# A change to a kernel

A Trainium2 kernel in raw Bass for eight cores. Each change is traced through the code before it is run; then its result is given, and at the end why.

## The inputs

From the reference program:

~~~python
D_MODEL = 2048
BATCH = 8
SEQ = 2048
DEPTH = 1
HEAD_DIM = 64
N_Q_HEADS = D_MODEL // HEAD_DIM
N_KV_HEADS = 4
GQA_GROUP = N_Q_HEADS // N_KV_HEADS
WINDOW = 128
GLA_HEADS = 4
GLA_DK = (D_MODEL // 2) // GLA_HEADS
GLA_DV = D_MODEL // GLA_HEADS
GLA_GATE_RANK = 16
GLA_GATE_NORMALIZER = 16.0
GLA_CHUNK = 64
FFN_HIDDEN = ((8 * D_MODEL // 3 + 255) // 256) * 256
RMS_EPS = 1e-6
MASK_VALUE = -1e30
IN_WIDTHS = (
    N_Q_HEADS * HEAD_DIM,
    N_KV_HEADS * HEAD_DIM,
    N_KV_HEADS * HEAD_DIM,
    GLA_HEADS * GLA_DK,
    GLA_HEADS * GLA_DK,
    GLA_HEADS * GLA_DV,
    GLA_GATE_RANK,
    GLA_HEADS * GLA_DV,
    D_MODEL,
    D_MODEL,
)
D_IN = sum(IN_WIDTHS)
kernel_name = "hybrid_swa_sink_gla_swiglu_block"
def setup_inputs(seed: int = 0) -> dict:
    key = jax.random.key(seed)
    ks = jax.random.split(key, 14)
    f32 = jnp.float32
    def normal(k, shape, scale):
        return jax.random.normal(k, shape, f32) * scale
    return {
        "x": jax.random.normal(ks[0], (BATCH, SEQ, D_MODEL), f32),
        "norm1_w": 1.0 + normal(ks[1], (DEPTH, D_MODEL), 0.02),
        "w_in": normal(ks[2], (DEPTH, D_MODEL, D_IN), D_MODEL ** -0.5),
        "gla_gate_w2": normal(ks[3], (DEPTH, GLA_GATE_RANK, GLA_HEADS * GLA_DK), GLA_GATE_RANK ** -0.5),
        "gla_gate_b": normal(ks[4], (DEPTH, GLA_HEADS * GLA_DK), 0.02),
        "attn_sinks": normal(ks[5], (DEPTH, N_Q_HEADS), 0.5),
        "gla_norm_w": 1.0 + normal(ks[6], (DEPTH, GLA_DV), 0.02),
        "w_out": normal(ks[7], (DEPTH, D_MODEL, D_MODEL), D_MODEL ** -0.5),
        "norm2_w": 1.0 + normal(ks[8], (DEPTH, D_MODEL), 0.02),
        "w_ffn_gate": normal(ks[9], (DEPTH, D_MODEL, FFN_HIDDEN), D_MODEL ** -0.5),
        "w_ffn_up": normal(ks[10], (DEPTH, D_MODEL, FFN_HIDDEN), D_MODEL ** -0.5),
        "w_ffn_down": normal(ks[11], (DEPTH, FFN_HIDDEN, D_MODEL), FFN_HIDDEN ** -0.5),
        "final_norm_w": 1.0 + normal(ks[12], (D_MODEL,), 0.02),
    }
~~~

## The kernel

This version passes the check below. Parts that the changes do not touch are left out, as marked.

~~~python
import numpy as np
import concourse.bass as bass
import concourse.mybir as mybir
from collections import deque
from concourse.bass_utils import run_bass_kernel_spmd
F32 = mybir.dt.float32
BF16 = mybir.dt.bfloat16
AF = mybir.ActivationFunctionType
ALU = mybir.AluOpType
AX = mybir.AxisListType
D = 2048
T = 2048
HT = 1024
NTL = HT // 128
KC = D // 128
FF = 5632
HC = FF // 128
DIN = 12816
O_AQ, O_AK, O_AV, O_GQ, O_GK, O_GV, O_GLR, O_GR, O_GA, O_GB = (
    0, 2048, 2304, 2560, 3584, 4608, 6656, 6672, 8720, 10768)
EPS = 1e-6
NEG = -30000.0
KB = 1024
CELLS = 8
PIECES = (8, 8, 7, 7, 7, 7)
POFF = (0, 8, 16, 23, 30, 37)
LAST = len(PIECES) - 1
FIRST = ([((O_AV, 256), (O_GLR, 16)), KC * 272], [((O_AK, 256),), KC * 256], [((O_AQ, 512),), KC * 512],
         [((O_GA, 512),), KC * 512])
class Signal:
    def __init__(self, nc, name, values, step=1):
        self.sem = nc.alloc_semaphore(name=name)
        self.name = name
        self.step = step
        self.n = 0
        self.values = values.setdefault(name, {})
        self.final = values["final"]
    def up(self, key):
        self.n += self.step
        assert not self.final or self.values[key] == self.n, (self.name, key)
        self.values[key] = self.n
        return self.sem, self.step
    def at(self, key):
        return self.values[key] if self.final else self.values.get(key, self.step)
class Queue:
    def __init__(self, engine):
        self.e = engine
        self.seen = {}
    def wait_ge(self, sig, key):
        v = sig.at(key)
        if self.seen.get(sig.name, 0) < v:
            self.e.wait_ge(sig.sem, v)
            self.seen[sig.name] = v
def sb(nc, name, off, shape, dt):
    n = 1
    for s in shape:
        n *= s
    flat = nc.alloc_sbuf_tensor_at(name, [128, n], dt, offset=off)[:, :]
    if len(shape) == 1:
        return flat
    if len(shape) == 2:
        return flat.rearrange("p (a b) -> p a b", a=shape[0])
    return flat.rearrange("p (a b c) -> p a b c", a=shape[0], b=shape[1])
NBIG, NUP, NDN = 30, HC, 4 * len(PIECES)
NHALF = NBIG + NUP + NDN
NLOADS = 2 * NHALF
def cells_of(i):
    half, n = divmod(i, NHALF)
    ring = 4 - 4 * half
    if n < NBIG:
        c = 2 * ((n + 2 * half) % 4)
        return c, c + 1
    if n < NBIG + NUP:
        return ring + (n - NBIG) % 4,
    return (ring + n - NBIG - NUP) % CELLS,
def turned_by_dma(h, t):
    return h < 3 or t < 4
def banks_of(u):
    return (0, 1, 2, 3) if u % 2 == 0 else (4, 5, 6, 7)
def make_plan():
    plan = []
    put = plan.append
# ... lines 83 to 85 left out
    def bank(pool, *freed):
        lst = pools[pool]
        b = lst[turn[pool] % len(lst)]
        turn[pool] += 1
        return b, hold(b, *freed)
    def hold(b, *freed):
        before, held[b] = held[b], freed
        return before
# ... lines 94 to 96 left out
    def load():
        i = count["load"]
        if i == NLOADS or any(cell_busy[c] for c in cells_of(i)):
            return False
        put(("load", i, sum([cell_freed[c] for c in cells_of(i)], ())))
        for c in cells_of(i):
            cell_busy[c] = True
        count["load"] = i + 1
        return True
    def take():
        i = count["take"]
        count["take"] = i + 1
        return i
    def done_with(i, key):
        free_cells(cells_of(i), key)
    def free_cells(cells, key):
        for c in cells:
            cell_busy[c], cell_freed[c] = False, (key,)
        while load():
            pass
    chain_q, side_q, par = deque(), deque(), []
    def step(q):
        while q:
            try:
                next(q[0])
                return
            except StopIteration:
                q.popleft()
    def step_all():
        for gen in list(par):
            try:
                next(gen)
            except StopIteration:
                par.remove(gen)
    def tick():
        step(chain_q)
        step(side_q)
        step_all()
    def drain_par():
        while par:
            step_all()
    def drain(q):
        while q:
            for _ in q.popleft():
                pass
    def spaced(gen):
        for _ in gen:
            yield
            yield
    def sleep(n):
        for _ in range(n):
            yield
    def turned(norm, half, t, qs):
        for q in qs:
            b, prev = bank("s", ("d_nm", ("x", norm, half, t, q)))
            put(("turn", norm, half, t, q, b, prev))
    def norm1_tile(t):
        put(("n1_sq", 0, t))
        yield
        put(("n1_sc", 0, t))
        yield
        turned(1, 0, t, range(2))
        yield
    def norm1_next():
        yield from sleep(24)
        ready = ()
        for tiles, after in (((0,), (2,)), ((1,), (3,)), ((2,), (4,)), ((3,), (5,)), ((4, 5), (6, 7)), ((6, 7), ())):
            for u in tiles:
                put(("n1_sq", 1, u))
                yield
            for u in ready:
                put(("x_mul", u))
            yield
            for u in tiles:
                put(("n1_sc", 1, u))
                yield
            for u in tiles:
                for q in range(4):
                    put(("x_turn", u, q))
                    yield
            yield from sleep(21 - 6 * len(tiles))
            for u in after:
                put(("x_load", 1, u))
            yield
            yield
            ready = tiles
        for u in ready:
            put(("x_mul", u))
        yield
    def norm2_tile(half, t):
        put(("n2_sc", half, t))
        yield
        turned(2, half, t, (0, 1))
        yield
    def glr_tile(half, t):
        yield
        yield
        b, prev = bank("s", ("a_pj", ("glr", half, t)))
        put(("glr", half, t, b, prev))
        yield
    def w2_split():
        for i in range(5):
            put(("w2", i))
            yield
            if i == 0:
                yield
    def attention(half):
        n = 32
        for i in range(n + 3):
            if 0 <= i - 3:
                put(("at_mask", half, i - 3))
            if 0 <= i - 1 < n:
                put(("at_sum", half, i - 1))
            if i < n:
                prev = sum([hold(b, ("d_at", ("sel", half, i))) for b in (3, 4, 5, 6)], ())
                put(("at_score", half, i, prev))
            yield
            if i < n:
                put(("at_exp", half, i))
            if 0 <= i - 3:
                prev = hold(7, ("d_at", ("out", half, i - 3)))
                put(("at_pv", half, i - 3, prev))
            if 0 <= i - 1 < n:
                put(("at_turn", half, i - 1))
            yield
    gate_bank = ["s"]
    def gates_pre(half, h, tb):
        for dk in range(2):
            key = (half, h, tb, dk)
            b, prev = bank(gate_bank[0], ("a_gt", ("l",) + key))
            put(("gt_mm", half, h, tb, dk, b, prev))
            yield
        put(("gt_log", half, h, tb))
        yield
        put(("gt_sub", half, h, tb))
        for dk in range(2):
            yield
            put(("gt_scan", half, h, tb, dk))
        yield
        put(("gt_mid", half, h, tb))
        yield
    def gates_side(half, h):
        yield from gates_pre(half, h, 0)
        put(("gt_eg", half, h, 0))
        put(("gt_ei", half, h, 0))
        yield
        yield from gates_pre(half, h, 1)
    def chain_pair(half, h, t0):
        def c1(t):
            ba, pa = bank("s", ("d_ch", ("am", half, h, t)))
            bk, pk = (None, None) if turned_by_dma(h, t) else bank("s", ("a_ch", ("kt", half, h, t)))
            put(("c1", half, h, t, ba, pa, bk, pk))
        def c2(t):
            bo, po = bank("s", ("d_ch", ("G", half, h, t)))
            b0, p0 = bank("s", ("d_ch", ("S", half, h, t, 0)))
            b1, p1 = bank("s", ("d_ch", ("S", half, h, t, 1)))
            put(("c2", half, h, t, bo, po, (b0, b1), (p0, p1)))
            if turned_by_dma(h, t):
                put(("G_turn", half, h, t))
        def c3(t):
            b, p = (None, None) if turned_by_dma(h, t) else bank("s", ("d_ch", ("mT", half, h, t)))
            put(("c3", half, h, t, b, p))
# ... lines 259 to 284 left out
        for tb in range(2):
# ... lines 286 to 299 left out
        def settle():
            drain(chain_q)
            gate_bank[0] = "s"
            if h == 0 and half == 0:
                put(("v_prev",))
            if h + 1 < 4:
                side_q.append(gates_side(half, h + 1))
            put(("s_init", half, h))
            put(("k_turn", half, h))
# ... lines 309 to 367 left out
        def classic(sub, tb):
            n = 2 * tb + sub
            bg, pg = bank("m", ("a_ff", ("s", half, n)))
            put(("fg", half, n, sub, tb, ig, bg, pg))
            tick()
            bu, pu = bank("m", ("d_ff", (half, sub, tb)))
            put(("fu", half, n, sub, tb, iu, bu, pu))
            if (sub, tb) == (1, 1):
                done_with(ig, ("p_ff", ("g", half, n)))
                done_with(iu, ("p_ff", ("u", half, n)))
            tick()
# ... lines 379 to 403 left out
        up = u % 2
# ... lines 405 to 410 left out
        def product(m, b, first):
            put(("prod", half, u, m, i, b, done[b] if first else (), first))
            if m % 2:
                tick()
        def w_sum(name):
            if u + 1 < NUP:
                put(("w_sum", half, u + 1, name))
# ... lines 418 to 438 left out
    def final_first(t):
        put(("f_sum", 0, t))
        for g in range(4):
            put(("f_ld", t, g))
            yield
        yield from sleep(2)
        for g in range(4):
            put(("f_sc", t, g))
            yield
            put(("f_st", t, g))
        yield from sleep(3)
    def scale_last():
        for g in range(3):
            put(("t_pre", g))
            yield
    def tail_last(t):
        put(("f_sum", 1, t))
        put(("t_last", t))
        yield
    def tail_tile(t):
        put(("f_sum", 1, t))
        yield
        put(("t_tile", t))
        if t in (0, 1):
            yield
            put(("t_ld", t + 2))
# ... lines 465 to 511 left out
    norm1 = [norm1_tile(t) for t in range(NTL)]
    def norm_step(t, n=1):
        if t < NTL:
            for _ in range(n):
                next(norm1[t])
# ... lines 517 to 521 left out
    for half in range(2):
# ... lines 523 to 525 left out
        iv, ik = take(), take()
        if half == 0:
            norm_step(0)
            norm_step(1)
            for _ in range(3):
                load()
            norm_step(0, 2)
            norm_step(1)
        for t in range(NTL):
            if half == 0:
                norm_step(t + 2)
                norm_step(t + 1)
                norm_step(t + 2)
            b, prev = bank("m", ("a_pj", ("v", half, t)))
            put(("v", half, t, iv, b, prev))
            par.append(glr_tile(half, t))
            tick()
        for tb in range(2):
            for kp in range(2):
                b, prev = bank("m", ("d_k", (1, half, tb, kp)), ("a_pj", ("k", 0, half, tb, kp)))
# ... lines 546 to 554 left out
        for kvh in range(4):
            iq, ig = take(), take()
            for tb in range(2):
# ... lines 558 to 562 left out
                    tick()
                for pr in range(4):
                    b, prev = bank("m", ("a_pj", ("g", half, kvh, tb, pr)))
                    put(("g", half, kvh, tb, pr, ig, b, prev))
                    if pr == 3 and tb == 1:
                        done_with(ig, ("p_pj", ("g", half, kvh, tb, pr)))
                    if (kvh, tb, pr) == (0, 0, 1):
                        chain_q.append(attention(half))
                    tick()
            if kvh == 1:
                gate_bank[0] = "m"
                side_q.append(spaced(gates_side(half, 0)))
        drain(side_q)
# ... lines 576 to 582 left out
def build_program(nc, values):
    def din(name, shape):
        return nc.dram_tensor(name, list(shape), F32, kind="ExternalInput").ap()
# ... lines 586 to 601 left out
    out = nc.dram_tensor("out", [T, D], F32, kind="ExternalOutput").ap()
    hd = nc.dram_tensor("hd", [T, D], F32, kind="Internal").ap()
    w2d = nc.dram_tensor("w2d", [96, 1024], BF16, kind="Internal").ap()
    sd = nc.dram_tensor("sd", [4, 128, 1024], F32, kind="Internal").ap()
# ... lines 606 to 612 left out
    def at(off, shape, dt):
        n = 4 if dt == F32 else 2
        for s in shape:
            n *= s
        assert off + n <= 212736, (off, shape)
        names[0] += 1
        return off, n, names[0], shape, dt
    def alloc(name, off, shape, dt):
        off, _, i, shape, dt = at(off, shape, dt)
        return sb(nc, "%s%d" % (name, i), base + off, shape, dt)
# ... lines 623 to 638 left out
    XO = C0 + 64 * KB
    X = alloc("X", XO, [KC, HT], BF16)
    MT = XO + 32 * KB
    mT = alloc("mT", MT, [KC, HT], BF16)
    M0 = MT + 32 * KB
# ... lines 644 to 646 left out
    kT = [alloc("kT", M0 + o_ * KB, [HT], BF16) for o_ in (44, 46, 36, 38)]
    vT = alloc("vT", M0 + 8 * KB, [NTL, 256], BF16)
    a_sel = alloc("a_sel", M0 + 12 * KB, [8, 128], F32)
    a_P = [alloc("a_P", M0 + o_ * KB, [8, 128], BF16) for o_ in (16, 18, 68)]
    a_q = [alloc("a_q", M0 + o_ * KB, [4, 512], BF16) for o_ in (40, 20)]
    a_sg = [alloc("a_sg", M0 + o_ * KB, [4, 512], BF16) for o_ in (32, 24)]
    a_tmp = [alloc("a_tmp", M0 + o_ * KB, [512], F32) for o_ in (28, 30)]
    a_pc = [alloc("a_pc", M0 + o_ * KB, [8, 128], BF16) for o_ in (0, 70)]
    a_pp = alloc("a_pp", M0 + 2 * KB, [8, 128], BF16)
    a_sm = [alloc("a_sm", M0 + 4 * KB + 256 * j, [2, 8], F32) for j in range(4)]
    a_sd = [alloc("a_sd", M0 + 5 * KB + 256 * j, [5, 8], F32) for j in range(4)]
    nsink = alloc("nsink", M0 + 6 * KB, [32], F32)
    Sst = [alloc("Sst", M0 + 4 * KB * j, [2, 512], F32) for j in range(2)]
    Sbf = [alloc("Sbf", M0 + 8 * KB + 2 * KB * j, [2, 512], BF16) for j in range(2)]
    g_v = [alloc("g_v", M0 + (12 + j) * KB, [512], BF16) for j in range(4)]
    g_rs = [alloc("g_rs", M0 + (16 + j) * KB, [512], BF16) for j in range(4)]
    g_tmp = [alloc("g_tmp", M0 + (20 + 2 * j) * KB, [512], F32) for j in range(2)]
    g_S2 = [alloc("g_S2", M0 + (24 + 2 * j) * KB, [512], F32) for j in range(2)]
# ... lines 665 to 693 left out
    xs = [dict([(n, alloc("xs", C0 + (32 * h + 8 + 8 * j) * KB, [8, 512], BF16)) for j, n in enumerate("ABC")],
               D=xq[0, 1], E=xq[1, 0]) for h in range(2)]
# ... lines 696 to 703 left out
    ps = [nc.alloc_psum_tensor("ps%d" % i, [128, 512], F32) for i in range(3)]
    psS = nc.alloc_psum_tensor("psS", [128, 4, 512], F32)
    ps += [psS[:, i, :] for i in range(4)]
    ps.append(nc.alloc_psum_tensor("ps7", [128, 512], F32))
    sview = psS[:, :, :].rearrange("p b (c k) -> p (b c) k", c=2)
    def turned8(b):
        return ps[b][:, :].bitcast(BF16).rearrange("p (a b) -> p a b", a=8)
    def turned_view(b):
        return ps[b][:, 0:256].bitcast(BF16).rearrange("p (a b) -> p a b", a=4)
    def flat(ap):
        return ap.rearrange("p a b -> p (a b)")
    def col(j):
        return stat[:, j:j + 1]
    def norm_cols(norm, t):
        j = {1: 0, 2: 24, "f": 48, "g": 72}[norm] + 3 * t
        return col(j), col(j + 1), col(j + 2)
    def xbuf(half, t):
        return xn0[t] if half == 0 else xnr[t % 2]
    def hview(half, t, g):
        r0 = half * HT + t * 128
        return hd[r0:r0 + 128, g * 512:(g + 1) * 512]
    def oview(half, t, g):
        r0 = half * HT + t * 128
        return out[r0:r0 + 128, g * 512:(g + 1) * 512]
# ... lines 728 to 733 left out
        for kvh in range(1, 4):
# ... lines 735 to 750 left out
    def weights(i):
        c = cells_of(i)
        return wsl[c[0] // 2] if len(c) == 2 else wcl[c[0]]
    def slot_cols(i, n):
        return weights(i)[:, 0:KC * n].rearrange("p (k c) -> p k c", k=KC)
    def w_quarter(i, r, c):
        return slot_cols(i, 256)[:, 8 * r:8 * r + 8, 128 * c:128 * c + 128]
    def w_extra(half, u, name):
        return wx[half][(3 * u + "ADE".index(name)) % 4]
    def ff_load(half, u):
        return half * NHALF + NBIG + u
    def sig(name, step=1):
        return Signal(nc, name, values, step)
    def dsig(name):
        return Signal(nc, name, values, 16)
    p_tr, p_pj, p_at, p_ch, p_wo, p_ff, p_dn = [sig(s) for s in (
        "p_tr", "p_pj", "p_at", "p_ch", "p_wo", "p_ff", "p_dn")]
    a_nm, a_pj, a_at, a_gt, a_gl, a_ch, a_wo, a_ff, a_dn, a_fin = [sig(s) for s in (
        "a_nm", "a_pj", "a_at", "a_gt", "a_gl", "a_ch", "a_wo", "a_ff", "a_dn", "a_fin")]
    d_c, d_nm, d_k, d_at, d_w2, d_gt, d_gl, d_ch, d_wo, d_ff, d_dn, d_fin, d_xs, d_ws = [sig(s) for s in (
        "d_c", "d_nm", "d_k", "d_at", "d_w2", "d_gt", "d_gl", "d_ch", "d_wo", "d_ff", "d_dn", "d_fin", "d_xs", "d_ws")]
    g_rs_, g_sp, g_sg, g_at, g_mi, g_gb, g_ch, g_ff, g_fin = [sig(s) for s in (
        "g_rs", "g_sp", "g_sg", "g_at", "g_mi", "g_gb", "g_ch", "g_ff", "g_fin")]
    l_c = [dsig("l_c%d" % i) for i in range(6)]
    l_x = [dsig("l_x%d" % i) for i in range(8)]
    l_xr = [dsig("l_xr%d" % i) for i in range(2)]
    l_w = [dsig("l_w%d" % i) for i in range(CELLS)]
    l_f = [dsig("l_f%d" % i) for i in range(4)]
    s_f = [dsig("s_f%d" % i) for i in range(4)]
    l_w2r, s_w2, l_w2, l_gn, l_fn = [dsig(s) for s in ("l_g2r", "s_g2", "l_g2", "l_gn", "l_fn")]
    x_at = [dsig("x_at%d" % i) for i in range(2)]
    x_kt = [dsig("x_kt%d" % i) for i in range(2)]
    x_G = [dsig("x_G%d" % i) for i in range(2)]
    x_n = [dsig("x_n%d" % i) for i in range(2)]
    l_S = [dsig("l_S%d" % i) for i in range(2)]
    s_S = [dsig("s_S%d" % i) for i in range(2)]
    l_h = [dsig("l_h%d" % i) for i in range(8)]
# ... lines 788 to 794 left out
    def tensor_program(pe):
        on = Queue(pe)
        def bank_free(prev):
            for s, key in prev:
                on.wait_ge(signals[s], key)
        def loaded(i):
            on.wait_ge(l_w[cells_of(i)[0]], (i, len(loads[i]) - 1))
        def group(o, lhs, rhs, n=KC):
            for k in range(n):
                ins = pe.matmul(o, lhsT=lhs(k), rhs=rhs(k), start=k == 0, stop=k == n - 1)
            return ins
        def turned4(tv, src, n=4):
            for j in range(n):
                ins = pe.transpose(out=tv[:, j, :], in_=src(j), identity=identb)
            return ins
        def feat(i, c0, tb, b, n=512):
            w = slot_cols(i, n)
            return group(ps[b][:, :], lambda k: w[:, k, c0:c0 + 128], lambda k: X[:, k, tb * 512:(tb + 1) * 512])
        def tok(i, n, t, b):
            w = slot_cols(i, n)
            return group(ps[b][:, 0:n], lambda k: X[:, k, t * 128:(t + 1) * 128], lambda k: w[:, k, 0:n])
        def x_block(norm, half, tb):
            for t in range(tb * 4, tb * 4 + 4):
                on.wait_ge(d_nm, ("x", norm, half, t, 1))
        for kind, *st in plan:
# ... lines 820 to 845 left out
            elif kind in ("q", "g"):
                half, kvh, tb, pr, i, b, prev = st
                loaded(i)
                bank_free(prev)
                feat(i, pr * 128, tb, b).then_inc(*p_pj.up((kind, half, kvh, tb, pr)))
            elif kind == "at_score":
                half, i, prev = st
# ... lines 853 to 860 left out
                for pr in range(4):
                    for hf in range(2):
                        hs = slice(hf * 64, hf * 64 + 64)
                        o = ps[3 + hf * 2 + pr // 2]
                        c0 = (pr % 2) * 256
                        q = a_q[tb][hs, pr, n * 128:(n + 1) * 128]
                        if gb > 0:
                            ins = pe.matmul(o[:, c0:c0 + 256], lhsT=q, rhs=kT[kvh][hs, (gb - 1) * 128:(gb + 1) * 128],
                                            start=True, stop=True)
                        else:
                            if half == 1:
                                pe.matmul(o[:, c0:c0 + 128], lhsT=q, rhs=kprev[hs, kvh, :], start=True, stop=True)
                            ins = pe.matmul(o[:, c0 + 128:c0 + 256], lhsT=q, rhs=kT[kvh][hs, 0:128], start=True,
                                            stop=True)
                ins.then_inc(*p_at.up(("score", half, i)))
            elif kind == "at_pv":
                half, i, prev = st
                kvh, tb, n = i // 8, i // 4 % 2, i % 4
                gb = tb * 4 + n
                on.wait_ge(d_at, ("mask", half, i))
                bank_free(prev)
                blocks = []
                if gb > 0:
                    blocks.append((vT[:, gb - 1, kvh * 64:(kvh + 1) * 64], a_pp))
                elif half == 1:
                    on.wait_ge(g_mi, "v_prev")
                    blocks.append((vprev[:, kvh, :], a_pp))
                blocks.append((vT[:, gb, kvh * 64:(kvh + 1) * 64], a_pc[i % 2]))
                for j, (v, p) in enumerate(blocks):
                    for hf in range(2):
                        ins = pe.matmul(ps[7][hf * 64:hf * 64 + 64, :], lhsT=v, rhs=p[:, hf * 4:hf * 4 + 4, :],
                                        start=j == 0, stop=j == len(blocks) - 1)
                ins.then_inc(*p_at.up(("pv", half, i)))
            elif kind == "gt_mm":
                half, h, tb, dk, b, prev = st
# ... lines 896 to 901 left out
                pe.matmul(ps[b][:, :], lhsT=w2S[0:96, h * 256 + dk * 128:h * 256 + (dk + 1) * 128],
                          rhs=glrS[0:96, tb * 512:(tb + 1) * 512], start=True, stop=True).then_inc(
                    *p_ch.up(("gt", half, h, tb, dk)))
            elif kind in ("gq", "gk"):
# ... lines 906 to 1008 left out
    def scalar_program(act):
        on = Queue(act)
        on.wait_ge(d_c, "pconst")
        act.activation(out=ssb[:, 0:1], in_=pconst[:, 0:1], func=AF.Square).then_inc(*a_nm.up("table"))
        for kind, *st in plan:
# ... lines 1014 to 1043 left out
            elif kind == "q":
                half, kvh, tb, pr, i, b, prev = st
                on.wait_ge(p_pj, ("q", half, kvh, tb, pr))
                act.copy(out=a_q[tb][:, pr, :], in_=ps[b][:, :]).then_inc(*a_pj.up(("q", half, kvh, tb, pr)))
            elif kind == "g":
                half, kvh, tb, pr, i, b, prev = st
                on.wait_ge(p_pj, ("g", half, kvh, tb, pr))
                if (kvh, tb, pr) >= (0, 0, 2):
                    before = (half, kvh, tb, pr - 2) if pr >= 2 else (half, kvh - (tb == 0), 1 - tb, pr + 2)
                    on.wait_ge(g_sg, before)
                act.activation(out=a_tmp[pr % 2], in_=ps[b][:, :], func=AF.Tanh, scale=0.5).then_inc(
                    *a_pj.up(("g", half, kvh, tb, pr)))
            elif kind == "at_score":
                half, i, prev = st
                on.wait_ge(p_at, ("score", half, i))
                if i > 0:
                    on.wait_ge(a_at, ("P", half, i - 1))
                if half == 0 and i % 8 == 0:
                    ins = act.activation(out=a_sel, in_=sview[:, :, 128:256], func=AF.Copy, scale=0.0, bias=NEG)
                else:
                    ins = act.activation(out=a_sel, in_=sview[:, :, 0:128], func=AF.Copy)
                ins.then_inc(*a_at.up(("sel", half, i)))
            elif kind == "at_exp":
                half, i = st
                on.wait_ge(d_at, ("neg", half, i))
                if i >= 3:
                    on.wait_ge(x_at[(i - 3) % 2], (half, i - 3))
                for h in range(8):
                    ins = act.activation(out=a_P[i % 3][:, h, :], in_=a_sel[:, h, :], func=AF.Exp, scale=0.125,
                                         bias=a_sm[i % 4][:, 1, h:h + 1])
                ins.then_inc(*a_at.up(("P", half, i)))
                on.wait_ge(d_at, ("sd", half, i))
                act.activation(out=a_sd[i % 4][:, 1, :], in_=a_sd[i % 4][:, 0, :], func=AF.Exp).then_inc(
                    *a_at.up(("sd", half, i)))
            elif kind == "gt_mm":
                half, h, tb, dk, b, prev = st
                on.wait_ge(d_gt, ("m", half, h, tb, dk))
                if (h, tb) > (0, 0):
                    on.wait_ge(d_gt, ("mid", half) + ((h, 0) if tb else (h - 1, 1)))
                    on.wait_ge(a_gt, ("c", half) + ((h, 0) if tb else (h - 1, 1)))
                act.activation(out=gl[:, dk, :], in_=ps[b][:, :], func=AF.Abs,
                               bias=gbias[:, h * 2 + dk:h * 2 + dk + 1]).then_inc(*a_gt.up(("l", half, h, tb, dk)))
            elif kind == "gt_log":
                half, h, tb = st
                on.wait_ge(a_gt, ("l", half, h, tb, 1))
                act.activation(out=flat(gl), in_=flat(gl), func=AF.Exp, scale=-1.0).then_inc(
                    *a_gt.up(("e", half, h, tb)))
                on.wait_ge(a_gt, ("e", half, h, tb))
                act.activation(out=flat(gl), in_=flat(gl), func=AF.Ln, bias=1.0).then_inc(
                    *a_gt.up(("n", half, h, tb)))
            elif kind == "gt_eg":
                half, h, tb = st
                on.wait_ge(d_gt, ("mid", half, h, tb))
                if (h, tb) > (0, 0):
                    on.wait_ge(d_gl, ("q", half) + ((h, 0) if tb else (h - 1, 1)) + (1,))
                act.activation(out=flat(eg), in_=flat(gm), func=AF.Exp, scale=1.0 / 16).then_inc(
                    *a_gt.up(("g", half, h, tb)))
            elif kind == "gt_ei":
# ... lines 1102 to 1210 left out
            elif kind == "dn_ev":
# ... lines 1212 to 1217 left out
                act.activation(out=junk[t % 3], in_=dst, func=AF.Square,
                               accum_out=ssb[:, 32 + t * 4 + g:32 + t * 4 + g + 1]).then_inc(*a_dn.up((half, n)))
            elif kind == "t_last":
                t, = st
# ... lines 1222 to 1228 left out
    def vector_program(dve):
        on = Queue(dve)
        tt, stt, ts = dve.tensor_tensor, dve.scalar_tensor_tensor, dve.tensor_scalar
        def out_rows(half, hc):
            if half == 1 and hc >= 36:
                for j in range(4):
                    on.wait_ge(s_f[j], NTL - 1)
        for kind, *st in plan:
            if kind == "init":
                dve.memset(pconst, -0.5).then_inc(*d_c.up("pconst"))
                on.wait_ge(l_c[1], 0)
                for j, dst in enumerate((identb, tri, trip, triq)):
                    ins = dve.tensor_copy(out=dst, in_=cst_tmp[:, j, :])
                ins.then_inc(*d_c.up("cst"))
            elif kind == "n1_sc":
                half, t = st
                on.wait_ge(g_rs_, (1, half, t))
# ... lines 1246 to 1254 left out
            elif kind == "turn":
                norm, half, t, q, b, prev = st
                on.wait_ge(p_tr, (norm, half, t, q))
                on.wait_ge(l_c[0 if norm == 1 else 2], 0)
                w = nw[:, norm - 1, q * 8:(q + 1) * 8].unsqueeze(2).to_broadcast([128, 8, 128])
                tt(out=X[:, q * 8:(q + 1) * 8, t * 128:(t + 1) * 128], in0=turned8(b), in1=w,
# ... lines 1261 to 1300 left out
            elif kind == "at_score":
# ... lines 1302 to 1305 left out
                mq = triq.bitcast(mybir.dt.uint16).unsqueeze(1).to_broadcast([128, 8, 128])
                dve.copy_predicated(a_sel, mq, sview[:, :, 128:256]).then_inc(*d_at.up(("sel", half, i)))
                on.wait_ge(d_at, ("sel", half, i))
                dve.tensor_reduce(out=sm[:, 0, :], in_=a_sel, axis=AX.X, op=ALU.max).then_inc(
                    *d_at.up(("max", half, i)))
                on.wait_ge(d_k, ("sink", half))
                on.wait_ge(d_at, ("max", half, i))
                stt(out=sm[:, 1, :], in0=sm[:, 0, :], scalar=-0.125, in1=nsink[:, kvh * 8:(kvh + 1) * 8], op0=ALU.mult,
                    op1=ALU.min).then_inc(*d_at.up(("neg", half, i)))
                on.wait_ge(d_at, ("neg", half, i))
                if i >= 4:
                    on.wait_ge(g_at, (half, i - 4))
                tt(out=sd_[:, 0, :], in0=sink[:, kvh * 8:(kvh + 1) * 8], in1=sm[:, 1, :], op=ALU.add).then_inc(
                    *d_at.up(("sd", half, i)))
            elif kind == "at_sum":
                half, i = st
                sd_ = a_sd[i % 4]
                on.wait_ge(a_at, ("sd", half, i))
                dve.tensor_reduce(out=sd_[:, 2, :], in_=a_P[i % 3], axis=AX.X, op=ALU.add).then_inc(
                    *d_at.up(("u1", half, i)))
                on.wait_ge(d_at, ("u1", half, i))
                tt(out=sd_[:, 3, :], in0=sd_[:, 2, :], in1=sd_[:, 1, :], op=ALU.add).then_inc(
                    *d_at.up(("u2", half, i)))
                on.wait_ge(d_at, ("u2", half, i))
                dve.reciprocal(out=sd_[:, 4, :], in_=sd_[:, 3, :]).then_inc(*d_at.up(("sum", half, i)))
            elif kind == "at_mask":
                half, i = st
                gb = i // 4 % 2 * 4 + i % 4
                pc = a_pc[i % 2]
                on.wait_ge(x_at[i % 2], (half, i))
                if half * NTL + gb > 0:
                    if i > 0:
                        on.wait_ge(p_at, ("pv", half, i - 1))
                    tt(out=a_pp, in0=pc, in1=trip.unsqueeze(1).to_broadcast([128, 8, 128]), op=ALU.mult).then_inc(
                        *d_at.up(("prev", half, i)))
                    on.wait_ge(d_at, ("prev", half, i))
                tt(out=pc, in0=pc, in1=tri.unsqueeze(1).to_broadcast([128, 8, 128]), op=ALU.mult).then_inc(
                    *d_at.up(("mask", half, i)))
            elif kind == "at_pv":
                half, i, prev = st
                kvh, tb, n = i // 8, i // 4 % 2, i % 4
                t_ = (tb * 4 + n) * 128
                on.wait_ge(p_at, ("pv", half, i))
                on.wait_ge(g_sg, (half, kvh, tb, 3))
                tt(out=mT[:, kvh * 4:(kvh + 1) * 4, t_:t_ + 128], in0=ps[7][:, :].rearrange("p (a b) -> p a b", a=4),
                   in1=a_sg[tb][:, :, n * 128:(n + 1) * 128], op=ALU.mult).then_inc(*d_at.up(("out", half, i)))
            elif kind == "gt_mm":
                half, h, tb, dk, b, prev = st
                on.wait_ge(p_ch, ("gt", half, h, tb, dk))
                on.wait_ge(l_c[4], 0)
                if (h, tb) > (0, 0):
                    on.wait_ge(a_gt, ("c", half) + ((h, 0) if tb else (h - 1, 1)))
                ts(out=gm[:, dk, :], in0=ps[b][:, :], scalar1=gbias[:, h * 2 + dk:h * 2 + dk + 1], scalar2=0.0,
                   op0=ALU.add, op1=ALU.min).then_inc(*d_gt.up(("m", half, h, tb, dk)))
            elif kind == "gt_sub":
                half, h, tb = st
                on.wait_ge(a_gt, ("n", half, h, tb))
                on.wait_ge(d_gt, ("m", half, h, tb, 1))
                tt(out=flat(gm), in0=flat(gm), in1=flat(gl), op=ALU.subtract).then_inc(*d_gt.up(("s", half, h, tb)))
            elif kind == "gt_scan":
                half, h, tb, dk = st
                on.wait_ge(g_mi, ("scan", half))
                on.wait_ge(d_gt, ("s", half, h, tb))
                dve.tensor_tensor_scan(out=gl[:, dk, :], data0=scanm, data1=gm[:, dk, :], initial=0.0, op0=ALU.mult,
                                       op1=ALU.add).then_inc(*d_gt.up(("c", half, h, tb, dk)))
            elif kind == "gt_mid":
                half, h, tb = st
                on.wait_ge(d_gt, ("c", half, h, tb, 1))
                v = flat(gl).rearrange("p (a b) -> p a b", a=8)
                tt(out=flat(gm).rearrange("p (a b) -> p a b", a=8), in0=v,
                   in1=v[:, :, 63:64].to_broadcast([128, 8, 128]), op=ALU.subtract).then_inc(
                    *d_gt.up(("mid", half, h, tb)))
            elif kind == "gq":
                half, h, tb, dk, i, b, prev = st
                on.wait_ge(p_pj, ("gq", half, h, tb, dk))
                on.wait_ge(a_gt, ("g", half, h, tb))
                stt(out=qd[:, dk, tb * 512:(tb + 1) * 512], in0=ps[b][:, :], scalar=1.0 / 16, in1=eg[:, dk, :],
                    op0=ALU.mult, op1=ALU.mult).then_inc(*d_gl.up(("q", half, h, tb, dk)))
# ... lines 1384 to 1407 left out
            elif kind == "c2":
                half, h, t, bo, po, bu, pu = st
                on.wait_ge(a_gt, ("c", half, h, t // 4))
                for dk in range(2):
                    S = Sst[h % 2][:, dk, :]
# ... lines 1413 to 1422 left out
            elif kind == "c3":
                half, h, t, b, prev = st
                mv = mT[:, h * 4:(h + 1) * 4, t * 128:(t + 1) * 128]
                if not turned_by_dma(h, t):
                    on.wait_ge(p_ch, ("G", half, h, t))
                    G = turned_view(b)
                else:
                    on.wait_ge(x_G[t % 2], (half, h, t))
                    G = g_GT[t % 2]
# ... lines 1432 to 1573 left out
    def gpsimd_program(pool):
        on = Queue(pool)
        tt, ts, copy = pool.tensor_tensor, pool.tensor_scalar, pool.tensor_copy
        def rstd(cols, n, f, key):
            ss, mean, r = cols
            ts(out=mean, in0=ss, scalar1=f / n, scalar2=f * EPS, op0=ALU.mult, op1=ALU.add).then_inc(
                *g_rs_.up(("mean",) + key))
            on.wait_ge(d_c, "pconst")
            on.wait_ge(g_rs_, ("mean",) + key)
            tt(out=r, in0=mean, in1=pconst[:, 0:1], op=ALU.pow).then_inc(*g_rs_.up(key))
        for kind, *st in plan:
# ... lines 1585 to 1668 left out
            elif kind == "at_sum":
                half, i = st
                P = a_P[i % 3]
# ... lines 1672 to 1727 left out
    def sync_program(sp):
        on = Queue(sp)
        for kind, *st in plan:
            if kind == "init":
                sp.dma_start(out=nw[:, 0, :], in_=n1).then_inc(*l_c[0].up(0))
                sp.dma_start(out=cst_tmp, in_=cst).then_inc(*l_c[1].up(0))
                sp.dma_start(out=nw[:, 1, :], in_=n2).then_inc(*l_c[2].up(0))
                sp.dma_start(out=sink, in_=sink_l).then_inc(*l_c[3].up(0))
                sp.dma_start(out=gbias, in_=gb_d).then_inc(*l_c[4].up(0))
                sp.dma_start(out=w2m, in_=w2m_d).then_inc(*l_c[5].up(0))
            elif kind == "w2_load":
                on.wait_ge(s_w2, 0)
                on.wait_ge(x_n[0], (NTL - 2, 3))
                sp.dma_start(out=w2S[0:96, :], in_=w2d).then_inc(*l_w2.up("w2"))
            elif kind == "gnw":
                half, = st
                if half == 1:
                    on.wait_ge(a_dn, (0, 31))
                sp.dma_start(out=gnws, in_=gnw).then_inc(*l_gn.up(half))
            elif kind == "w2":
                i, = st
                if i == 0:
                    sp.dma_start(out=wt[0][0:96, :], in_=w2r).then_inc(*l_w2r.up(0))
                elif i == 4:
                    on.wait_ge(d_w2, "w2")
                    sp.dma_start(out=w2d, in_=w2S[0:96, :]).then_inc(*s_w2.up(0))
            elif kind == "at_turn":
                half, i = st
                on.wait_ge(g_at, (half, i))
                if i >= 2:
                    on.wait_ge(p_at, ("pv", half, i - 2))
                sp.dma_start_transpose(out=a_pc[i % 2], in_=flat(a_P[i % 3])).then_inc(*x_at[i % 2].up((half, i)))
            elif kind == "x_turn":
                t, q = st
                on.wait_ge(d_nm, ("sc", 1, 1, t))
                sp.dma_start_transpose(out=X[:, q * 4:(q + 1) * 4, t * 128:(t + 1) * 128],
                                       in_=xnr[t % 2][:, q * 512:(q + 1) * 512]).then_inc(*x_n[t % 2].up((t, q)))
            elif kind == "k_turn":
                half, h = st
                on.wait_ge(d_at, ("out", half, 31))
                for tb in range(2 if turned_by_dma(h, NTL - 1) else 1):
                    on.wait_ge(d_gl, ("k", half, h, tb, 1))
                    if h > 0:
                        on.wait_ge(p_ch, ("u", half, h - 1, tb * 4 + 3, 1))
                    for dk in range(2):
                        sp.dma_start_transpose(out=g_kt[tb][:, :, dk * 128:(dk + 1) * 128],
                                               in_=ki[:, dk, tb * 512:(tb + 1) * 512]).then_inc(
                            *x_kt[tb].up((half, h, dk)))
            elif kind == "G_turn":
# ... lines 1777 to 1780 left out
                elif h > 0:
                    on.wait_ge(d_ch, ("mT", half, h - 1, t + 6))
                sp.dma_start_transpose(out=g_GT[t % 2], in_=g_G[t % 2]).then_inc(*x_G[t % 2].up((half, h, t)))
            elif kind == "s_init":
                half, h = st
# ... lines 1786 to 1893 left out
def build_nc():
    values = {"final": False}
    build_program(bass.Bass("TRN2", target_bir_lowering=False), values)
    values["final"] = True
    nc = bass.Bass("TRN2", target_bir_lowering=False)
    build_program(nc, values)
    return nc
def _consts():
    j = np.arange(128)[:, None]
    i = np.arange(128)[None, :]
    cst = np.zeros((128, 4, 128), np.float32)
    cst[:, 0, :] = np.eye(128, dtype=np.float32)
    cst[:, 1, :] = np.where(j <= i, 1.0, 0.0)
    cst[:, 2, :] = np.where(j > i, 1.0, 0.0)
    cst[:, 3, :] = np.where(i <= j, 1.0, 0.0)
    return cst
def _w2m():
    m = np.zeros((128, 4), np.float32)
    for blk, piece in enumerate((0, 1, 2, 0, 1, 0)):
        m[blk * 16:(blk + 1) * 16, piece] = 1.0
    return m
def _col_layout(v):
    return np.ascontiguousarray(np.asarray(v, np.float32).reshape(KC, 128).T)
def _run(w, cols):
    b = np.concatenate([w[:, c:c + n] for c, n in cols], axis=1).reshape(KC, 128, -1)
    return np.ascontiguousarray(b.transpose(1, 0, 2).reshape(128, -1))
def make_in_maps(inputs, ncores=8):
# ... lines 1921 to 1926 left out
    shared = {
# ... lines 1928 to 1938 left out
        "w2r": np.ascontiguousarray(np.tile(f(inputs["gla_gate_w2"])[0], (6, 1))),
# ... lines 1940 to 1949 left out
def kernel(**inputs):
    nc = build_nc()
    in_maps = make_in_maps(inputs, 8)
    res = run_bass_kernel_spmd(nc, in_maps, core_ids=list(range(8)))
    return np.stack([np.asarray(r["out"], dtype=np.float32) for r in res.results], axis=0)
~~~

## The check

Each version is built for the chip and then run in the instruction-level simulator with its race detector on. The run must end, and the outputs must be finite and agree with the reference within bounds. A version can fail by a data race, a semaphore race, a deadlock, NaN or inf, wrong values, a read of memory that it has not written, or a refusal by the build. The simulator fills memory that was never written with NaN and refuses most reads of bytes that still belong to an earlier tile. The race detector takes semaphore waits and drains, with what follows from them, as order. Queue order serves between TensorE's matmuls and transposes, except in the row-tile case below; on another engine it does not order a compute instruction's write after an earlier compute instruction's read, whatever the distance. It also counts as data races, when nothing orders them, two engines on one PSUM bank and 32-partition quadrant, reads included; two matmuls from different row tiles of one tiling mode into one bank and quadrant; and two Pool instructions in which different Q7 cores both read or both write the same 16 partitions, the cores being counted from each operand's start partition. A wait on an engine's compute instruction covers its earlier compute instructions. Most reads of SBUF or PSUM bytes last written under another tensor's name are refused, padding included.

## Change 1, to the kernel above

~~~diff
--- before.py
+++ after.py
@@ -155,8 +155,9 @@
         yield
         put(("n1_sc", 0, t))
         yield
-        turned(1, 0, t, range(2))
-        yield
+        for q in range(2):
+            turned(1, 0, t, (q,))
+            yield
     def norm1_next():
         yield from sleep(24)
         ready = ()
@@ -202,9 +203,9 @@
                 yield
     def attention(half):
         n = 32
-        for i in range(n + 3):
-            if 0 <= i - 3:
-                put(("at_mask", half, i - 3))
+        for i in range(n + 4):
+            if 0 <= i - 4:
+                put(("at_mask", half, i - 4))
             if 0 <= i - 1 < n:
                 put(("at_sum", half, i - 1))
             if i < n:
@@ -213,9 +214,9 @@
             yield
             if i < n:
                 put(("at_exp", half, i))
-            if 0 <= i - 3:
-                prev = hold(7, ("d_at", ("out", half, i - 3)))
-                put(("at_pv", half, i - 3, prev))
+            if 0 <= i - 4:
+                prev = hold(7, ("d_at", ("out", half, i - 4)))
+                put(("at_pv", half, i - 4, prev))
             if 0 <= i - 1 < n:
                 put(("at_turn", half, i - 1))
             yield
@@ -223,7 +224,7 @@
     def gates_pre(half, h, tb):
         for dk in range(2):
             key = (half, h, tb, dk)
-            b, prev = bank(gate_bank[0], ("a_gt", ("l",) + key))
+            b, prev = bank(gate_bank[0], ("d_gt", ("m",) + key))
             put(("gt_mm", half, h, tb, dk, b, prev))
             yield
         put(("gt_log", half, h, tb))
@@ -529,13 +530,14 @@
             norm_step(1)
             for _ in range(3):
                 load()
-            norm_step(0, 2)
+            norm_step(0, 3)
             norm_step(1)
         for t in range(NTL):
             if half == 0:
                 norm_step(t + 2)
                 norm_step(t + 1)
                 norm_step(t + 2)
+                norm_step(t + 1)
             b, prev = bank("m", ("a_pj", ("v", half, t)))
             put(("v", half, t, iv, b, prev))
             par.append(glr_tile(half, t))
@@ -566,7 +568,7 @@
                     put(("g", half, kvh, tb, pr, ig, b, prev))
                     if pr == 3 and tb == 1:
                         done_with(ig, ("p_pj", ("g", half, kvh, tb, pr)))
-                    if (kvh, tb, pr) == (0, 0, 1):
+                    if (kvh, tb, pr) == (0, 0, 0):
                         chain_q.append(attention(half))
                     tick()
             if kvh == 1:
@@ -651,11 +653,11 @@
     a_q = [alloc("a_q", M0 + o_ * KB, [4, 512], BF16) for o_ in (40, 20)]
     a_sg = [alloc("a_sg", M0 + o_ * KB, [4, 512], BF16) for o_ in (32, 24)]
     a_tmp = [alloc("a_tmp", M0 + o_ * KB, [512], F32) for o_ in (28, 30)]
-    a_pc = [alloc("a_pc", M0 + o_ * KB, [8, 128], BF16) for o_ in (0, 70)]
+    a_pc = [alloc("a_pc", M0 + o_ * KB, [8, 128], BF16) for o_ in (0, 70, 6)]
     a_pp = alloc("a_pp", M0 + 2 * KB, [8, 128], BF16)
-    a_sm = [alloc("a_sm", M0 + 4 * KB + 256 * j, [2, 8], F32) for j in range(4)]
-    a_sd = [alloc("a_sd", M0 + 5 * KB + 256 * j, [5, 8], F32) for j in range(4)]
-    nsink = alloc("nsink", M0 + 6 * KB, [32], F32)
+    a_sm = [alloc("a_sm", M0 + 4 * KB + 64 * j, [2, 8], F32) for j in range(4)]
+    a_sd = [alloc("a_sd", M0 + 4 * KB + 256 + 192 * j, [5, 8], F32) for j in range(4)]
+    nsink = alloc("nsink", M0 + 5 * KB, [32], F32)
     Sst = [alloc("Sst", M0 + 4 * KB * j, [2, 512], F32) for j in range(2)]
     Sbf = [alloc("Sbf", M0 + 8 * KB + 2 * KB * j, [2, 512], BF16) for j in range(2)]
     g_v = [alloc("g_v", M0 + (12 + j) * KB, [512], BF16) for j in range(4)]
@@ -778,7 +780,7 @@
     l_f = [dsig("l_f%d" % i) for i in range(4)]
     s_f = [dsig("s_f%d" % i) for i in range(4)]
     l_w2r, s_w2, l_w2, l_gn, l_fn = [dsig(s) for s in ("l_g2r", "s_g2", "l_g2", "l_gn", "l_fn")]
-    x_at = [dsig("x_at%d" % i) for i in range(2)]
+    x_at = [dsig("x_at%d" % i) for i in range(3)]
     x_kt = [dsig("x_kt%d" % i) for i in range(2)]
     x_G = [dsig("x_G%d" % i) for i in range(2)]
     x_n = [dsig("x_n%d" % i) for i in range(2)]
@@ -865,8 +867,10 @@
                         c0 = (pr % 2) * 256
                         q = a_q[tb][hs, pr, n * 128:(n + 1) * 128]
                         if gb > 0:
-                            ins = pe.matmul(o[:, c0:c0 + 256], lhsT=q, rhs=kT[kvh][hs, (gb - 1) * 128:(gb + 1) * 128],
-                                            start=True, stop=True)
+                            for r in (0, 64):
+                                k0 = (gb - 1) * 128 + r
+                                ins = pe.matmul(o[r:r + 64, c0 + r:c0 + r + 192], lhsT=q[:, r:r + 64],
+                                                rhs=kT[kvh][hs, k0:k0 + 192], start=True, stop=True)
                         else:
                             if half == 1:
                                 pe.matmul(o[:, c0:c0 + 128], lhsT=q, rhs=kprev[hs, kvh, :], start=True, stop=True)
@@ -885,7 +889,7 @@
                 elif half == 1:
                     on.wait_ge(g_mi, "v_prev")
                     blocks.append((vprev[:, kvh, :], a_pp))
-                blocks.append((vT[:, gb, kvh * 64:(kvh + 1) * 64], a_pc[i % 2]))
+                blocks.append((vT[:, gb, kvh * 64:(kvh + 1) * 64], a_pc[i % 3]))
                 for j, (v, p) in enumerate(blocks):
                     for hf in range(2):
                         ins = pe.matmul(ps[7][hf * 64:hf * 64 + 64, :], lhsT=v, rhs=p[:, hf * 4:hf * 4 + 4, :],
@@ -1067,17 +1071,18 @@
                 half, i = st
                 on.wait_ge(d_at, ("neg", half, i))
                 if i >= 3:
-                    on.wait_ge(x_at[(i - 3) % 2], (half, i - 3))
+                    on.wait_ge(x_at[i % 3], (half, i - 3))
                 for h in range(8):
                     ins = act.activation(out=a_P[i % 3][:, h, :], in_=a_sel[:, h, :], func=AF.Exp, scale=0.125,
-                                         bias=a_sm[i % 4][:, 1, h:h + 1])
+                                         bias=a_sm[i % 4][:, 1, h:h + 1], accum_out=a_sd[i % 4][:, 2, h:h + 1])
                 ins.then_inc(*a_at.up(("P", half, i)))
                 on.wait_ge(d_at, ("sd", half, i))
                 act.activation(out=a_sd[i % 4][:, 1, :], in_=a_sd[i % 4][:, 0, :], func=AF.Exp).then_inc(
                     *a_at.up(("sd", half, i)))
             elif kind == "gt_mm":
                 half, h, tb, dk, b, prev = st
-                on.wait_ge(d_gt, ("m", half, h, tb, dk))
+                on.wait_ge(p_ch, ("gt", half, h, tb, dk))
+                on.wait_ge(l_c[4], 0)
                 if (h, tb) > (0, 0):
                     on.wait_ge(d_gt, ("mid", half) + ((h, 0) if tb else (h - 1, 1)))
                     on.wait_ge(a_gt, ("c", half) + ((h, 0) if tb else (h - 1, 1)))
@@ -1236,6 +1241,7 @@
         for kind, *st in plan:
             if kind == "init":
                 dve.memset(pconst, -0.5).then_inc(*d_c.up("pconst"))
+                dve.memset(psS[:, :, :], 0.0)
                 on.wait_ge(l_c[1], 0)
                 for j, dst in enumerate((identb, tri, trip, triq)):
                     ins = dve.tensor_copy(out=dst, in_=cst_tmp[:, j, :])
@@ -1321,9 +1327,6 @@
                 half, i = st
                 sd_ = a_sd[i % 4]
                 on.wait_ge(a_at, ("sd", half, i))
-                dve.tensor_reduce(out=sd_[:, 2, :], in_=a_P[i % 3], axis=AX.X, op=ALU.add).then_inc(
-                    *d_at.up(("u1", half, i)))
-                on.wait_ge(d_at, ("u1", half, i))
                 tt(out=sd_[:, 3, :], in0=sd_[:, 2, :], in1=sd_[:, 1, :], op=ALU.add).then_inc(
                     *d_at.up(("u2", half, i)))
                 on.wait_ge(d_at, ("u2", half, i))
@@ -1331,8 +1334,8 @@
             elif kind == "at_mask":
                 half, i = st
                 gb = i // 4 % 2 * 4 + i % 4
-                pc = a_pc[i % 2]
-                on.wait_ge(x_at[i % 2], (half, i))
+                pc = a_pc[i % 3]
+                on.wait_ge(x_at[i % 3], (half, i))
                 if half * NTL + gb > 0:
                     if i > 0:
                         on.wait_ge(p_at, ("pv", half, i - 1))
@@ -1351,10 +1354,7 @@
                    in1=a_sg[tb][:, :, n * 128:(n + 1) * 128], op=ALU.mult).then_inc(*d_at.up(("out", half, i)))
             elif kind == "gt_mm":
                 half, h, tb, dk, b, prev = st
-                on.wait_ge(p_ch, ("gt", half, h, tb, dk))
-                on.wait_ge(l_c[4], 0)
-                if (h, tb) > (0, 0):
-                    on.wait_ge(a_gt, ("c", half) + ((h, 0) if tb else (h - 1, 1)))
+                on.wait_ge(a_gt, ("l", half, h, tb, dk))
                 ts(out=gm[:, dk, :], in0=ps[b][:, :], scalar1=gbias[:, h * 2 + dk:h * 2 + dk + 1], scalar2=0.0,
                    op0=ALU.add, op1=ALU.min).then_inc(*d_gt.up(("m", half, h, tb, dk)))
             elif kind == "gt_sub":
@@ -1754,9 +1754,9 @@
             elif kind == "at_turn":
                 half, i = st
                 on.wait_ge(g_at, (half, i))
-                if i >= 2:
-                    on.wait_ge(p_at, ("pv", half, i - 2))
-                sp.dma_start_transpose(out=a_pc[i % 2], in_=flat(a_P[i % 3])).then_inc(*x_at[i % 2].up((half, i)))
+                if i >= 3:
+                    on.wait_ge(p_at, ("pv", half, i - 3))
+                sp.dma_start_transpose(out=a_pc[i % 3], in_=flat(a_P[i % 3])).then_inc(*x_at[i % 3].up((half, i)))
             elif kind == "x_turn":
                 t, q = st
                 on.wait_ge(d_nm, ("sc", 1, 1, t))
~~~

### Trace

1. Hunks, in order.
- `norm1_tile`: one turn per yield.
- `attention`: `n + 4` trips; mask and pv lag by 4.
- `gates_pre`: bank freed by `("d_gt", ("m",)+key)`.
- `norm_step` calls: counts raised, one call added.
- Attention queued at g `(0, 0, 0)`.
- `a_pc`: third slot at M0+6 KiB; `a_sm`, `a_sd`, `nsink` repacked.
- `x_at`: three semaphores.
- Score: one matmul becomes two, of 64 query rows and 192 keys.
- pv, mask, exp, turn: `% 3`.
- Exp: `accum_out` into `a_sd` row 2; the DVE reduce and its `u1` go.
- `gt_mm`: ACT reads the bank first, then DVE.
- Init: DVE memset of `psS`.

2. Norm counts. The generator now yields after sq, sc, turn 0 and turn 1, so four nexts are due. Tile 0 gets 1 + 3. Tile 1 gets 1 + 1 before the loop and two in trip 0. Tile 2 gets two in trip 0 as `t + 2` and two in trip 1 as `t + 1`. Tile 7 gets two in trip 5 and two in trip 6. All four land before `v(t)`, and none runs past the end, so no StopIteration escapes. q 0 precedes q 1, so a wait on `("x", norm, half, t, 1)` still covers both.

3. Score coverage. In the 256-column window, query j uses columns j+1 to j+128. For j = 0..63 that is 1..191, inside c0..c0+191. For j = 64..127 it is 65..255, inside c0+64..c0+255. Key bound: gb = 7, r = 64 gives k0 = 832, and 832 + 192 = 1024, the width of `kT`.

4. What do the unwritten corners hold? They are rows 64–127 with columns 0–63, and rows 0–63 with columns 192–255. ACT copies the first corner into `a_sel`, then `copy_predicated` with `triq` (i <= j) replaces it from the current block, since i < 64 <= j. The second corner has i >= 64 > j, so it is never selected. Max and exp therefore see only fresh scores. Never-written bytes are excluded by `dve.memset(psS[:, :, :], 0.0)`, under the same tensor name; later contents come from views of `psS` too.

5. Is the memset ordered before PE's first write to banks 3–6? It has no increment, but the `cst` increment follows it on DVE, on the last of the copies, the first of which produces `identb`, which the first transposes need. A wait on `cst` covers earlier DVE instructions. The PE turn lines are left out.

6. Tiling of the score. K is 64 rows at hf*64 and M is 64 at partition r: start partitions 0 or 64, legal. Bank is `3 + hf*2 + pr//2`, so row tile 0 writes only banks 3 and 4, row tile 64 only 5 and 6. The r pair shares a bank but lies in different quadrants, which the Trainium skill's PSUM page allows for column tiles. Every matmul has `start=True`; that page says it clears bits, not data, so the pr neighbour in the bank survives. Matmuls complete in program order per the TensorE page, so the increment on the last covers all sixteen.

7. Repacked space. `a_sm`: 4 × 64 B, 4096..4352. `a_sd`: 160 B at stride 192, ending 4352 + 576 + 160 = 5088. `nsink`: 5120..5248. `a_pc[2]`: 6144..8192, and `vT` starts at 8192. No overlap among these. All lie under `Sst[1]` (4096..8192), as three of them did before. `settle` drains attention before `s_init`, and `Sst[1]` belongs to odd h. The guards for half 1 and some allocations are left out; exp waits `neg`, which waits `("sink", half)`, so `at_turn(1, 2)` follows the `nsink` write at least.

8. Three slots. Trip k puts mask(k-4), sum(k-1), score(k), exp(k), pv(k-4), turn(k-1). Turn(k-1) waits pv(k-4), the previous holder of slot (k-1) % 3, and it is put just before. Exp(k) waits `x_at[k % 3]` at k-3, whose turn was put in trip k-2. Mask(k-4) waits a turn put in trip k-3. Every wait looks backward in the plan, so no cycle. Turn i+3 issues only after pv(i), hence after mask(i) has met `x_at` for i: one DMA in flight per semaphore. The last trip, k = 35, masks and consumes 31.

9. Does the longer lag outrun `a_sg` or `a_q`? The q loop is partly unseen; with one tick per pr a unit is 8 ticks. Score i falls at tick 2i + 4 and pv(i) at 2i + 13. For unit u the last pv is at 8u + 19, and the next g into the same `a_sg` is put before tick 8u + 20. So out(4u+3) is still earlier in the plan. For `a_q[0]`: score 3 is at tick 10 and its rewrite at 16; ACT waited `p_at` for score 3 in between. Score 4 at tick 12 follows the four q puts of ticks 8–11.

10. Accumulated sum. Row 2 of slot i % 4 was last read by `u2(i-4)` on DVE, before `neg(i)` in the single `d_at` count; exp waits `neg(i)`. DVE's add waits `a_at` sd(i), which ACT increments after the eight exps, so the value is there. Losing the `u1` wait: the add writes row 3 after reciprocal(i-4) read it. `a_at` sd(i) follows from ACT's wait on `d_at` sd(i), which is later than sum(i-4), so the write is ordered. `accum_out` is already taken by a Square in `dn_ev`, with columns reused in both halves. The sum is of unrounded exps instead of bf16 ones, a tiny shift. On P's own bytes, Pool's rewrite needs only exp done; its own lines are partly left out.

11. Gates. ACT now waits `p_ch` gt, `l_c[4]`, and the previous mid and c. DVE waits `a_gt` l, which carries all of those, so `gm` is not overwritten before ACT's last read of it. The two engines' reads of the bank stay serial. Freeing on `m` covers the ACT read, because m follows l. For (0, 0) of half 1, ACT's write of `gl` no longer follows DVE's m, but PE's gt matmul comes after many DVE results of the second half's norm and projections; its own waits are left out. No printed cycle arises: PE, then ACT, then DVE.

12. Weighing: no fault was found on the printed lines. The riskiest access is the read of unwritten `psS` corners; the memset together with the `triq` predicate closes it. Second is the third `a_pc` slot, where hidden neighbours in memory remain a residual risk. The forecast is a pass.

Verdict before the run: it passes the check (chance of passing: 81 in 100).

### Result

The version passed the check. It also gave the right result on a Trainium2 chip.

## Why change 1 passed

A near version failed with a data race:

~~~text
PsumBankConflict: PSUM bank conflict (core 0): DVE READ(ps0) and the earlier Activation READ(ps0) both use PSUM bank 0, partitions 0-31, and nothing orders them: the earlier instruction is Activation instruction #216 and engine DVE is only synchronized with Activation instructions through #215.
Prior Instruction I-19582 : ACT Activation out=[dt.float32@gl91_133_set:[[1024, 128], [1, 512]]] in=[dt.float32@ps0_set:[[512, 128], [1, 512]], dt.float32@gbias5_47_set:[[8, 128], [1, 1]], 1, 0] func=ActivationFunctionType.Abs  update:S[a_gt]++1
[cut]
~~~

From that version to this one:

~~~diff
--- before.py
+++ after.py
@@ -225,5 +225,5 @@
         for dk in range(2):
             key = (half, h, tb, dk)
-            b, prev = bank(gate_bank[0], ("a_gt", ("l",) + key), ("d_gt", ("m",) + key))
+            b, prev = bank(gate_bank[0], ("d_gt", ("m",) + key))
             put(("gt_mm", half, h, tb, dk, b, prev))
             yield
@@ -1355,8 +1355,5 @@
             elif kind == "gt_mm":
                 half, h, tb, dk, b, prev = st
-                on.wait_ge(p_ch, ("gt", half, h, tb, dk))
-                on.wait_ge(l_c[4], 0)
-                if (h, tb) > (0, 0):
-                    on.wait_ge(a_gt, ("c", half) + ((h, 0) if tb else (h - 1, 1)))
+                on.wait_ge(a_gt, ("l", half, h, tb, dk))
                 ts(out=gm[:, dk, :], in0=ps[b][:, :], scalar1=gbias[:, h * 2 + dk:h * 2 + dk + 1], scalar2=0.0,
                    op0=ALU.add, op1=ALU.min).then_inc(*d_gt.up(("m", half, h, tb, dk)))
~~~

The place where the near version broke is `gt_mm`, where ACT and DVE both read `ps[b]`. The change lets ACT start on `p_ch` instead of on DVE's `("m", ...)`, so the passing kernel's DVE-then-ACT order is gone. The new DVE wait, `on.wait_ge(a_gt, ("l", half, h, tb, dk))`, restores an order in the other direction.

The near version left DVE on `p_ch`, so one matmul released both readers. Its message shows this: ACT #216, `Abs` from `ps0` with `update:S[a_gt]++1`, while DVE is synchronized only through #215. The DVE instruction is cut from the message, but the `ts` of the same `gt_mm` is the only printed DVE read of what that matmul leaves in `ps[b]`, and its wait is what differs between the two versions. Waiting for `l` is waiting for that Abs.

The rule comes from the stated check and the message, and the Trainium skill's PSUM page agrees: two engines on one bank and quadrant collide, reads against reads included.

With `l` before `m`, freeing the bank on `("d_gt", ("m",) + key)` alone also covers ACT's read. The dropped `p_ch`, `l_c[4]` and previous `c` waits now stand on ACT ahead of the Abs.

The trace in hindsight. The forecast was right. Step 11 decided it: "The two engines' reads of the bank stay serial", with the freeing on `m` closed by `l` before `m`. Step 12 ranked the `psS` corners above this place, though the near version broke here.

Recounted: the four nexts per tile, the 832 + 192 = 1024 key bound, the corners, 5088 and 5248 bytes, ticks 2i + 4 and 2i + 13.

Steps 5, 7, 9, 10 and 11 rested partly on left-out lines; step 9 took one tick per q as given. The result settles their open doubts for this version: the hidden neighbours of the third `a_pc` slot, and `gl` at (0, 0) of half 1.

To carry over. When a change lets a second engine read a PSUM bank earlier, and the two share a 32-partition quadrant of it, check that one reader waits on the other's increment, or on something that follows from it, and not merely on the matmul that fills the bank; then check that what frees the bank follows both reads.
